# A change to a kernel

A Trainium2 kernel in Tile. Each change is traced through the code before it is run; then its result is given, and at the end why.

## The inputs

From the reference program:

~~~python
D_MODEL = 2048
BATCH = 1
SEQ = 256
DEPTH = 1
DEC_BATCH = 8
DEC_SEQ = 1
PAST_LEN = 2048
PAGE_SIZE = 128
GLA_HEADS = 4
GLA_DK = D_MODEL // 2
GLA_DV = D_MODEL
GLA_HK = GLA_DK // GLA_HEADS
GLA_HV = GLA_DV // GLA_HEADS
GLA_RANK = 16
GLA_GATE_NORM = 16.0
GLA_CHUNK = 64
CONV_DIM = D_MODEL // 2
CONV_K = 3
N_MEM = 256
MEM_HEADS = 4
MEM_DIM = D_MODEL // 2
MEM_HD = MEM_DIM // MEM_HEADS
D_FF = ((8 * D_MODEL // 3) + 127) // 128 * 128
FFN_CONV_K = 3
DN_ALPHA = (2 * DEPTH) ** 0.25
DN_BETA = (8 * DEPTH) ** -0.25
LN_EPS = 1e-5
RMS_EPS = 1e-6
SPLITS = (GLA_DK, GLA_DK, GLA_DV, GLA_DV, GLA_RANK, CONV_DIM, CONV_DIM, CONV_DIM, MEM_DIM, D_MODEL, D_MODEL, D_MODEL)
IN_COLS = sum(SPLITS)
SPLIT_POINTS = tuple(int(s) for s in np.cumsum(SPLITS)[:-1])
kernel_name = 'hybrid_gla_shortconv_memxattn_deepnorm_step'
~~~

The reference program's inputs, by name, type and shape:

~~~text
x_prompt: float32 [1, 256, 2048]
x_sample: float32 [8, 1, 2048]
mem_prompt: float32 [1, 256, 2048]
cache_mem_k: float32 [1, 8, 256, 4, 256]
cache_mem_v: float32 [1, 8, 256, 4, 256]
state_gla: float32 [1, 8, 4, 256, 512]
state_conv: float32 [1, 8, 2, 1024]
state_ffn_conv: float32 [1, 8, 2, 5504]
w_in: float32 [1, 2048, 16400]
w_gla_a2: float32 [1, 16, 1024]
b_gla_a2: float32 [1, 1024]
g_gla_norm: float32 [1, 512]
w_gla_out: float32 [1, 2048, 2048]
w_conv: float32 [1, 3, 1024]
w_conv_out: float32 [1, 1024, 2048]
w_mem_k: float32 [1, 2048, 1024]
w_mem_v: float32 [1, 2048, 1024]
w_mem_out: float32 [1, 1024, 2048]
w_o: float32 [1, 2048, 2048]
ln1_g: float32 [1, 2048]
ln1_b: float32 [1, 2048]
w_ffn_gate: float32 [1, 2048, 5504]
w_ffn_up: float32 [1, 2048, 5504]
w_ffn_conv: float32 [1, 3, 5504]
b_ffn_conv: float32 [1, 5504]
w_ffn_down: float32 [1, 5504, 2048]
ln2_g: float32 [1, 2048]
ln2_b: float32 [1, 2048]
~~~

## The kernel

This version passes the check below. Parts that the changes do not touch are left out, as marked.

~~~python
import math
from contextlib import ExitStack
import concourse.bass as bass
import concourse.tile as tile
from concourse import mybir
from concourse.masks import make_identity
from concourse._compat import with_exitstack
F32 = mybir.dt.float32
F32R = mybir.dt.float32r
I32 = mybir.dt.int32
AF = mybir.ActivationFunctionType
ALU = mybir.AluOpType
AX = mybir.AxisListType
PSUM = bass.MemoryType.PSUM
P = 128
NP = 256
NS = 8
NT = NP + NS
D = 2048
DFF = 5504
H = 4
HK = 256
HV = 512
ALPHA = 2.0 ** 0.25
LN_EPS = 1e-5
RMS_EPS = 1e-6
Q0, K0, V0, G0, A0, CB0, CC0, CH0, MQ0, ZA0, ZB0, ZM0 = (
    0, 1024, 2048, 4096, 6144, 6160, 7184, 8208, 9232, 10256, 12304, 14352)
@with_exitstack
def layer_kernel(ctx, tc, x_prompt, x_sample, mem_prompt, cache_mem_k, cache_mem_v, state_gla, state_conv,
                 state_ffn_conv, w_in, w_gla_a2, b_gla_a2, g_gla_norm, w_gla_out, w_conv, w_conv_out, w_mem_k,
                 w_mem_v, w_mem_out, w_o, ln1_g, ln1_b, w_ffn_gate, w_ffn_up, w_ffn_conv, b_ffn_conv, w_ffn_down,
                 ln2_g, ln2_b, y_p, y_s, o_mk, o_mv, o_pgla, o_pconv, o_pffn, o_sgla, o_sconv, o_sffn):
    nc = tc.nc
    V, S, G, T = nc.vector, nc.scalar, nc.gpsimd, nc.tensor
    sb = ctx.enter_context(tc.tile_pool(name="sb", bufs=1))
    ps = ctx.enter_context(tc.tile_pool(name="ps", bufs=1, space=PSUM))
    dr = ctx.enter_context(tc.tile_pool(name="dr", bufs=1, space=bass.MemoryType.DRAM))
    uid = [0]
    def nm(base):
        uid[0] += 1
        return f"{base}_{uid[0]}"
    def big(dt=F32, shape=(P, 4, NT)):
        return sb.tile(list(shape), dt, tag="T4", bufs=17, name=nm("T4"))
    def g4(dt=F32, shape=(P, 4, NT)):
        return sb.tile(list(shape), dt, tag="G4", bufs=4, name=nm("G4"))
    def t2(dt=F32, shape=(P, 2, NT)):
        return sb.tile(list(shape), dt, tag="T2", bufs=8, name=nm("T2"))
    def s4(shape, dt=F32):
        return sb.tile(list(shape), dt, tag="S4", bufs=3, name=nm("S4"))
    def tiny(shape, dt=F32):
        return sb.tile(list(shape), dt, tag="tiny", bufs=8, name=nm("ty"))
    def small():
        return ps.tile([P, 512], F32, tag="sm", bufs=2, name=nm("sm"))
    xc, xs = [], []
    for c in range(4):
        t = big(F32, (P, 2, 512))
        for m in range(2):
            (nc.sync if m else S).dma_start(t[:, m], x_prompt[0, m * P:(m + 1) * P, c * 512:(c + 1) * 512])
        xc.append(t)
        if c % 2 == 0:
            xs.append(s4((NS, 1024)))
            S.dma_start(xs[-1], x_sample[:, 0, c * 512:c * 512 + 1024])
    ident = sb.tile([P, P], F32, name="ident")
    make_identity(nc, ident)
    ones = sb.tile([P, P], F32, name="ones")
    V.memset(ones, 1.0 / D)
    onesm = sb.tile([P, P], F32, name="onesm")
    V.memset(onesm, 1.0 / 512.0)
    epsc = sb.tile([P, 2], F32, name="epsc")
    V.memset(epsc[:, 0:1], RMS_EPS)
    V.memset(epsc[:, 1:2], LN_EPS)
    warm = small()
    for _ in range(9):
        T.matmul(warm[:, 0:P], ones, ones, start=True, stop=True)
    LEVELS = (1, 2, 4, 8, 16, 32, 64)
    NV = 8 + 16 + 16 + 24 + 4 + 32
    smask = sb.tile([P, NP], F32, name="smask")
    masks = sb.tile([P, len(LEVELS), P], F32, name="masks")
    strip = sb.tile([P, 2 * P], F32R, name="strip")
    hot64 = sb.tile([64, 32], F32R, name="hot64")
    hots = sb.tile([64, 2, 32], F32, name="hots")
    vcol = sb.tile([P, NV], F32, name="vcol")
    fcol = sb.tile([P, 172], F32, name="fcol")
    hot = lambda h, b: hot64[:, h * NS + b:h * NS + b + 1].to_broadcast([64, P])
    pick = lambda b: strip[:, P - b:2 * P - b]
    def constants():
        zs = t2(F32, (P, 2 * P))
# ... lines 89 to 91 left out
        for e in range(2):
            o = hots[:, e]
            G.memset(o, 1.0)
            G.affine_select(out=o, in_=o, pattern=[[-16, H], [-1, NS]], compare_op=ALU.is_equal, fill=0.0,
                            base=-8 * e, channel_multiplier=1)
        V.tensor_add(hot64, hots[:, 0], hots[:, 1])
# ... lines 98 to 109 left out
        pt = small()
        T.transpose(pt[:, 0:NV], vrow, ident[:NV, :NV])
        V.tensor_copy(vcol, pt[:, 0:NV])
        pt = small()
# ... lines 114 to 119 left out
        for li, l in enumerate(LEVELS):
# ... lines 121 to 137 left out
    def put(load, work):
        queue.append([load, work, None])
    def ahead(n):
        k = 0
        for it in queue:
            if it[0] is not None:
                it[2] = it[0]()
                it[0] = None
            if it[2] is not None:
                k += 1
            if k >= n:
                break
    def pop():
        ahead(1)
        it = queue.pop(0)
        it[1](it[2])
        ahead(2)
    gens = []
    def step():
        if gens and next(gens[0], None) is None:
            gens.pop(0)
    waiting = []
    def later(n, f):
        waiting.append((clock[0] + n, f))
    def due(all_=False):
        for it in [w for w in waiting if all_ or w[0] <= clock[0]]:
            waiting.remove(it)
            it[1]()
    def tick():
        clock[0] += 1
        due()
        step()
        if queue and clock[0] % clock[1] == 0:
            pop()
    def flush():
        while queue:
            pop()
        while waiting:
            due(True)
    def finish():
        while gens:
            step()
        while waiting:
            due(True)
    lead = [0]
    def granule(srcs, n, ncols):
        lead[0] += 1
        with tc.high_priority(offset=0 if lead[0] <= 8 else 700):
            st = sb.tile([P, n, ncols], F32, tag="ws", bufs=4, name=nm("ws"))
            for a, o in srcs:
                c = a.shape[-1]
                nc.sync.dma_start(st[:, :, o:o + c], a.rearrange("(k p) c -> p k c", p=P))
        with tc.high_priority(offset=450):
            wh = sb.tile([P, n, ncols], F32R, tag="wh", bufs=3, name=nm("wh"))
            wl = sb.tile([P, n, ncols], F32R, tag="wl", bufs=3, name=nm("wl"))
            S.copy(wh, st)
            V.tensor_sub(wl, st, wh.bitcast(F32))
        return wh, wl
    def group(srcs, nk, xh, xl, k0=0, gk=2):
        ncols = sum(c for _, _, c in srcs)
        nt = (ncols + P - 1) // P
        pts = [ps.tile([P, 512], F32, tag="mm", bufs=5, name=nm("mm")) for _ in range(nt)]
        for g in range(0, nk, gk):
            n = min(gk, nk - g)
            o, lst = 0, []
            for w, c0, c in srcs:
                lst.append((w[(k0 + g) * P:(k0 + g + n) * P, c0:c0 + c], o))
                o += c
            wh, wl = granule(lst, n, ncols)
            for j in range(nt):
                cs = slice(j * P, (j + 1) * P)
                for t in range(n):
                    kt = g + t
                    T.matmul(pts[j][:, :NT], wh[:, t, cs], xh(kt), start=(kt == 0), stop=False)
                    T.matmul(pts[j][:, :NT], wh[:, t, cs], xl(kt), start=False, stop=False)
                    T.matmul(pts[j][:, :NT], wl[:, t, cs], xh(kt), start=False, stop=(kt == nk - 1))
            tick()
        return [p[:, :NT] for p in pts]
    def split(dh, dl, src):
        S.copy(dh, src)
        V.tensor_sub(dl, src, dh.bitcast(F32))
    XH = sb.tile([P, 16, NT], F32R, tag="XH", name="XH")
    XL = sb.tile([P, 16, NT], F32R, tag="XL", name="XL")
    for kt in range(16):
        pt = small()
        for m in range(2):
            T.transpose(pt[:, m * P:(m + 1) * P], xc[kt // 4][:, m, kt % 4 * P:(kt % 4 + 1) * P], ident)
        T.transpose(pt[:, NP:NT], xs[kt // 8][:, kt % 8 * P:(kt % 8 + 1) * P], ident[:NS, :NS])
        split(XH[:, kt], XL[:, kt], pt[:, :NT])
    xh = lambda kt: XH[:, kt]
    xl = lambda kt: XL[:, kt]
    win = w_in[0]
    view = lambda tiles: (lambda kt: tiles[kt // 4][:, kt % 4])
    mqT = []
    qs = sb.tile([P, 2, H, 16], F32R, name="qs")
    for c in range(2):
        pm = group([(win, MQ0 + c * 512, 512)], 16, xh, xl)
        t = big()
        for j in range(4):
            (S.copy if j % 2 else V.tensor_copy)(t[:, j], pm[j])
        tv = t.rearrange("p (h d) t -> p d h t", d=2)[:, :, :, NP:NT]
        for d in range(2):
            a = qs[:, d, 2 * c:2 * c + 2]
            V.tensor_copy(a[:, :, 0:8], tv[:, d])
            V.tensor_sub(a[:, :, 8:16], tv[:, d], a[:, :, 0:8].bitcast(F32))
        mqT.append(t)
        if c == 0:
            constants()
            mc = []
            for e in range(4):
                t = big(F32, (P, 2, 512))
                G.dma_start(t, mem_prompt[0, :, e * 512:(e + 1) * 512].rearrange("(m p) c -> p m c", p=P))
                mc.append(t)
    qr = sb.tile([64, HK], F32R, name="qr")
    pt = small()
    for d in range(2):
        T.transpose(pt[0:64, d * P:(d + 1) * P], qs[:, d].rearrange("p h c -> p (h c)").bitcast(F32), ident)
    V.tensor_copy(qr, pt[0:64, 0:HK])
    mh = [big(F32R, (P, 4, NP)) for _ in range(4)]
    ml = [big(F32R, (P, 4, NP)) for _ in range(4)]
    for k2_ in range(8):
        pt = small()
        kt = 2 * k2_
        for a in range(2):
            for m in range(2):
                T.transpose(pt[:, (2 * a + m) * P:(2 * a + m + 1) * P],
                            mc[kt // 4][:, m, (kt % 4 + a) * P:(kt % 4 + a + 1) * P], ident)
        split(mh[kt // 4][:, kt % 4:kt % 4 + 2], ml[kt // 4][:, kt % 4:kt % 4 + 2],
              pt.rearrange("p (a t) -> p a t", a=2))
    ls = sb.tile([P, 2, 32], F32, name="ls")
    pS = sb.tile([P, 2, 32], F32, name="pS")
    omS = sb.tile([P, 8, NS], F32, name="omS")
    def key_unit(b, c):
        def load():
            kc = s4((P, 2, 512))
            nc.sync.dma_start(kc, cache_mem_k[0, b, :, 2 * c:2 * c + 2].rearrange("(t m) h d -> m t (h d)", m=P))
            return kc
        def work(kc):
            pb = small()
            for hh in range(2):
                T.matmul(pb[:, hh * HK:(hh + 1) * HK], hot(2 * c + hh, b), qr, start=True, stop=True)
            for hh in range(2):
                i = b * H + 2 * c + hh
                for m in range(2):
                    junk = t2(F32, (P, HK))
                    V.scalar_tensor_tensor(junk, kc[:, m, hh * HK:(hh + 1) * HK], 1.0, pb[:, hh * HK:(hh + 1) * HK],
                                           ALU.mult, ALU.mult, accum_out=ls[:, m, i:i + 1])
        put(load, work)
    def softmax_unit(_):
        pt = small()
        for m in range(2):
            T.transpose(pt[0:32, m * P:(m + 1) * P], ls[:, m], ident)
        mx = tiny((32, 4))
        V.tensor_reduce(mx[:, 0:1], pt[0:32, 0:NP], AX.X, ALU.max)
        V.tensor_scalar(mx[:, 1:2], mx[:, 0:1], -1.0 / 16.0, None, ALU.mult)
        pp = t2(F32, (32, NP))
        S.activation(pp, pt[0:32, 0:NP], AF.Exp, bias=mx[:, 1:2], scale=1.0 / 16.0, accum_out=mx[:, 2:3])
        V.reciprocal(mx[:, 3:4], mx[:, 2:3])
        V.tensor_scalar(pp, pp, mx[:, 3:4], None, ALU.mult)
        pt = small()
        for m in range(2):
            T.transpose(pt[:, m * 32:(m + 1) * 32], pp[:, m * P:(m + 1) * P], ident[:32, :32])
        V.tensor_copy(pS, pt[:, 0:64].rearrange("p (m c) -> p m c", m=2))
    def sum_rows(accs, b, z, dst):
        zh, zl = t2(F32R, (P, 512)), t2(F32R, (P, 512))
        S.copy(zh, z)
        V.tensor_sub(zl, z, zh.bitcast(F32))
        def product():
            if b == 0:
                accs[0] = ps.tile([P, 512], F32, tag="acc", bufs=1, name=nm("acc"))
            T.matmul(accs[0], pick(b), zh, start=(b == 0), stop=False)
            T.matmul(accs[0], pick(b), zl, start=False, stop=(b == NS - 1))
            if b == NS - 1:
                r = t2(F32, (NS, 512))
                S.copy(r, accs[0][0:NS])
                later(1, lambda: turn(r))
        def turn(r):
            pt = small()
            for j in range(4):
                T.transpose(pt[:, j * NS:(j + 1) * NS], r[:, j * P:(j + 1) * P], ident[:NS, :NS])
            V.tensor_copy(dst, pt[:, 0:4 * NS].rearrange("p (j b) -> p j b", j=4))
        later(1, product)
    vacc = [None]
    def value_unit(b, c):
        def load():
            vc = s4((P, 2, 512))
            nc.sync.dma_start(vc, cache_mem_v[0, b, :, 2 * c:2 * c + 2].rearrange("(t m) h d -> m t (h d)", m=P))
            return vc
        def work(vc):
            z = t2(F32, (P, 512))
            for hh in range(2):
                i = b * H + 2 * c + hh
                ds = slice(hh * HK, (hh + 1) * HK)
                S.activation(z[:, ds], vc[:, 0, ds], AF.Copy, scale=pS[:, 0, i:i + 1])
                V.scalar_tensor_tensor(z[:, ds], vc[:, 1, ds], pS[:, 1, i:i + 1], z[:, ds], ALU.mult, ALU.add)
            sum_rows(vacc, b, z, omS[:, 4 * c:4 * c + 4])
        put(load, work)
    for b in range(NS):
        for c in range(2):
            key_unit(b, c)
    clock[1] = 2
    mtok = {}
    for name, w, dst in (("k", w_mem_k[0], o_mk), ("v", w_mem_v[0], o_mv)):
        mt_ = [big(F32, (P, 1024)) for _ in range(2)]
        for c in range(2):
            pts = [ps.tile([P, 512], F32, tag="mm", bufs=5, name=nm("mm")) for _ in range(2)]
# ... lines 344 to 411 left out
    aT = sb.tile([16, NT], F32, name="aT")
# ... lines 413 to 415 left out
    qks = sb.tile([P, 2, H, 2, NS], F32, name="qks")
    eas = sb.tile([P, H, 2, NS], F32, name="eas")
    vs = sb.tile([P, 4, H, 16], F32R, name="vs")
    spill = dr.tile([H, P, 1536], F32, name="spill")
    o_heads = []
    def head(h, q, k, vf):
        la = t2()
        mn = t2()
        for kt in range(2):
# ... lines 425 to 428 left out
        S.activation(la, la, AF.Exp, scale=-1.0)
        S.activation(la, la, AF.Ln, bias=1.0)
        V.tensor_sub(la, mn, la)
        S.activation(eas[:, h], la[:, :, NP:NT], AF.Exp, scale=1.0 / 16.0)
        yield 1
        L = t2(F32, (P, 2, NP))
        for kt in range(2):
            V.tensor_tensor_scan(L[:, kt], smask, la[:, kt, 0:NP], 0.0, ALU.mult, ALU.add)
        L4 = L.rearrange("p k (c t) -> p (k c) t", t=64)
        Lc = L.rearrange("p k (c t) -> p k c t", t=64)
        D1 = t2(F32, (P, 2, NP))
        D4 = D1.rearrange("p k (c t) -> p (k c) t", t=64)
        Dc = D1.rearrange("p k (c t) -> p k c t", t=64)
        V.tensor_sub(D4, L4[:, :, 63:64].to_broadcast([P, 8, 64]), L4)
        Tc = lambda c: Lc[:, :, c, 63:64]
        sc = t2(F32, (P, 3, P))
        intra = sc[:, 0:3:2, :]
        def gram(a, b, blocks):
            pg = small()
            for i, (s0, t0) in enumerate(blocks):
                for kt in range(2):
                    T.matmul(pg[:, i * P:(i + 1) * P], a[:, kt, s0:s0 + P], b[:, kt, t0:t0 + P],
                             start=(kt == 0), stop=(kt == 1))
            return pg
        yield 1
        DIAG = ((0, 0), (P, P))
        pg = gram(k, q, DIAG)
        V.tensor_tensor(intra, pg[:, 0:256].rearrange("p (i t) -> p i t", t=P),
                        ident.unsqueeze(1).to_broadcast([P, 2, P]), ALU.mult)
        pending = []
        def level(li, E):
            pg = gram(E, E, DIAG)
            V.copy_predicated(intra, masks[:, li].unsqueeze(1).to_broadcast([P, 2, P]).bitcast(I32),
                              pg[:, 0:256].rearrange("p (i t) -> p i t", t=P))
        for li, l in enumerate(LEVELS):
            E = t2(F32, (P, 2, NP))
            if l < 64:
                Lv = L.rearrange("p k (b w) -> p (k b) w", w=2 * l)
                Ev = E.rearrange("p k (b w) -> p (k b) w", w=2 * l)
                ref = Lv[:, :, l - 1:l].to_broadcast([P, 2 * NP // (2 * l), l])
                G.tensor_tensor(Ev[:, :, 0:l], ref, Lv[:, :, 0:l], ALU.subtract)
                G.tensor_tensor(Ev[:, :, l:2 * l], Lv[:, :, l:2 * l], ref, ALU.subtract)
                S.activation(E, E, AF.Exp, scale=1.0 / 16.0)
            else:
                Ec = E.rearrange("p k (c t) -> p (k c) t", t=64)
                S.activation(Ec[:, 0::2], D4[:, 0::2], AF.Exp, scale=1.0 / 16.0)
                S.activation(Ec[:, 1::2], L4[:, 1::2], AF.Exp, scale=1.0 / 16.0)
            Eb = E.rearrange("p k (b w) -> p k b w", w=2 * l)
            kb = k[:, :, 0:NP].rearrange("p k (b w) -> p k b w", w=2 * l)
            qb = q[:, :, 0:NP].rearrange("p k (b w) -> p k b w", w=2 * l)
            V.tensor_mul(Eb[:, :, :, 0:l], Eb[:, :, :, 0:l], kb[:, :, :, 0:l])
            V.tensor_mul(Eb[:, :, :, l:2 * l], Eb[:, :, :, l:2 * l], qb[:, :, :, l:2 * l])
            pending.append((li, E))
            if li:
                level(*pending.pop(0))
            yield 1
        E = t2(F32, (P, 2, NP))
        RD = t2(F32, (P, 2, NP))
        Rc = RD.rearrange("p k (c t) -> p k c t", t=64)
        Ec = E.rearrange("p k (c t) -> p k c t", t=64)
        T23 = tiny((P, 2, 1))
        bc = lambda a: a.to_broadcast([P, 2, 64])
        G.tensor_tensor(T23, Tc(2), Tc(3), ALU.add)
        G.tensor_tensor(Ec[:, :, 0], Dc[:, :, 0], bc(Tc(1)), ALU.add)
        G.tensor_copy(Ec[:, :, 1], Dc[:, :, 1])
        G.tensor_copy(Ec[:, :, 2], Lc[:, :, 2])
        G.tensor_tensor(Ec[:, :, 3], Lc[:, :, 3], bc(Tc(2)), ALU.add)
        G.tensor_tensor(RD[:, :, 0:P], E[:, :, 0:P], T23.to_broadcast([P, 2, P]), ALU.add)
        G.tensor_tensor(Rc[:, :, 2], Dc[:, :, 2], bc(Tc(3)), ALU.add)
        G.tensor_copy(Rc[:, :, 3], Dc[:, :, 3])
        S.activation(E, E, AF.Exp, scale=1.0 / 16.0)
        V.tensor_mul(E[:, :, 0:P], E[:, :, 0:P], k[:, :, 0:P])
        V.tensor_mul(E[:, :, P:NP], E[:, :, P:NP], q[:, :, P:NP])
        level(*pending.pop(0))
        yield 1
        pg = gram(E, E, ((0, P),))
        V.tensor_copy(sc[:, 1], pg[:, 0:P])
        S.activation(RD, RD, AF.Exp, scale=1.0 / 16.0)
        V.tensor_mul(RD, RD, k[:, :, 0:NP])
        yield 1
        vt = big(F32, (P, 2, 512))
        for st in range(2):
            pt = small()
            for j in range(4):
                T.transpose(pt[:, j * P:(j + 1) * P], vf[:, j, st * P:(st + 1) * P], ident)
            (S.copy if st else V.tensor_copy)(vt[:, st], pt)
        yield 1
        kd = t2(F32, (P, 2, NP))
        pt = small()
        for st in range(2):
            for kt in range(2):
                T.transpose(pt[:, (2 * st + kt) * P:(2 * st + kt + 1) * P], RD[:, kt, st * P:(st + 1) * P], ident)
        V.tensor_copy(kd, pt.rearrange("p (s k) -> p s k", s=2))
        G.dma_start(spill[h, :, 0:1024], vt.rearrange("p s v -> p (s v)"))
        G.dma_start(spill[h, :, 1024:1536], kd.rearrange("p s v -> p (s v)"))
        yield 1
        oh = o_heads[h]
        for j in range(4):
            pt = small()
            T.matmul(pt[:, 0:NP], vt[:, 0, j * P:(j + 1) * P], sc[:, 0:2].rearrange("p a b -> p (a b)"),
                     start=True, stop=False)
            T.matmul(pt[:, P:NP], vt[:, 1, j * P:(j + 1) * P], sc[:, 2], start=False, stop=True)
            (S.copy if j % 2 else V.tensor_copy)(oh[:, j, 0:NP], pt[:, 0:NP])
    def final_state(h):
        vt = s4((P, 2, 512))
        kd = t2(F32, (P, 2, NP))
        nc.sync.dma_start(vt.rearrange("p s v -> p (s v)"), spill[h, :, 0:1024])
        nc.sync.dma_start(kd.rearrange("p s v -> p (s v)"), spill[h, :, 1024:1536])
        sfin = g4(F32, (P, 2, 512))
        for kt in range(2):
            pt = small()
            for st in range(2):
                T.matmul(pt, kd[:, st, kt * P:(kt + 1) * P], vt[:, st], start=(st == 0), stop=(st == 1))
            S.copy(sfin[:, kt], pt)
        G.dma_start(o_pgla[0, 0, h].rearrange("(k p) v -> p k v", p=P), sfin)
    def step_unit(h, b):
        def load():
            sg = s4((P, 2, 512))
            nc.sync.dma_start(sg, state_gla[0, b, h].rearrange("(k p) v -> p k v", p=P))
            return sg
        def work(sg):
            pb = small()
            T.matmul(pb, hot(h, b), vr, start=True, stop=True)
            for kt in range(2):
                S.activation(sg[:, kt], sg[:, kt], AF.Copy, scale=eas[:, h, kt, b:b + 1])
                V.scalar_tensor_tensor(sg[:, kt], pb, qks[:, 1, h, kt, b:b + 1], sg[:, kt], ALU.mult, ALU.add)
            G.dma_start(o_sgla[0, b, h].rearrange("(k p) v -> p k v", p=P), sg)
            z = t2(F32, (P, 512))
            S.activation(z, sg[:, 0], AF.Copy, scale=qks[:, 0, h, 0, b:b + 1])
            V.scalar_tensor_tensor(z, sg[:, 1], qks[:, 0, h, 1, b:b + 1], z, ALU.mult, ALU.add)
            sum_rows(vacc, b, z, o_heads[h][:, :, NP:NT])
        put(load, work)
    for pair in range(2):
        pq = group([(win, Q0 + pair * 512, 512)], 16, xh, xl)
        q2 = big()
        for j in range(4):
            S.activation(q2[:, j], pq[j], AF.Copy, scale=1.0 / 16.0)
        pk = group([(win, K0 + pair * 512, 512)], 16, xh, xl)
        k2 = big()
        for j in range(4):
# ... lines 569 to 584 left out
    vr = sb.tile([64, 512], F32R, name="vr")
    pt = small()
# ... lines 587 to 594 left out
    for c in range(4):
# ... lines 596 to 599 left out
        pm = group([(w_mem_out[0], c * 512, 512)], 8, view(omh), view(oml))
# ... lines 601 to 603 left out
        merged.append(m)
    def dwconv(acc, z, st, w0, w1, w2, bias=None):
        if bias is None:
            S.activation(acc, z, AF.Copy, scale=w2)
        else:
            S.activation(acc, z, AF.Identity, scale=w2, bias=bias)
        V.scalar_tensor_tensor(acc[:, 1:NP], z[:, 0:NP - 1], w1, acc[:, 1:NP], ALU.mult, ALU.add)
        V.scalar_tensor_tensor(acc[:, 2:NP], z[:, 0:NP - 2], w0, acc[:, 2:NP], ALU.mult, ALU.add)
        V.scalar_tensor_tensor(acc[:, NP:NT], st[:, 1:16:2], w1, acc[:, NP:NT], ALU.mult, ALU.add)
        V.scalar_tensor_tensor(acc[:, NP:NT], st[:, 0:16:2], w0, acc[:, NP:NT], ALU.mult, ALU.add)
    def last_rows(z, n, c0, o_p, o_s):
        pt = small()
        for j in range(n):
            T.transpose(pt[0:10, j * P:(j + 1) * P], z[:, j], ident)
        r = t2(F32, (10, n * P))
        V.tensor_copy(r, pt[0:10, 0:n * P])
        G.dma_start(o_p[0, 0, :, c0:c0 + n * P], r[0:2])
        G.dma_start(o_s[0, :, 1, c0:c0 + n * P], r[2:10])
    def past(src, c0, n):
        r = t2(F32, (16, n * P))
        G.dma_start(r, src[0, :, :, c0:c0 + n * P].rearrange("b j c -> (b j) c"))
        def turn():
            pt = small()
            for j in range(n):
                T.transpose(pt[:, j * 16:(j + 1) * 16], r[:, j * P:(j + 1) * P], ident[:16, :16])
            t = sb.tile([P, n, 16], F32, tag="past", bufs=2, name=nm("past"))
            V.tensor_copy(t, pt[:, 0:16 * n].rearrange("p (j c) -> p j c", j=n))
            return t
        return turn
# ... lines 633 to 663 left out
        pm = group([(w_conv_out[0], c * 512, 512)], 8, view(uh), view(ul))
# ... lines 665 to 675 left out
        pt = small()
# ... lines 677 to 680 left out
    for h in range(H):
# ... lines 682 to 687 left out
        for j in range(4):
            S.activation(sg[:, j], pg[j], AF.Silu)
            V.tensor_mul(o[:, j], o[:, j], sg[:, j])
            split(a[:, j], b[:, j], o[:, j])
        gh.append(a)
        gl.append(b)
    mgh, mgl = [], []
    for c in range(4):
        pz = group([(win, ZA0 + c * 512, 512)], 16, xh, xl)
        sg = g4()
        for j in range(4):
            S.activation(sg[:, j], pz[j], AF.Sigmoid)
        pm = group([(w_gla_out[0], c * 512, 512)], 16, view(gh), view(gl))
        a, b = big(F32R), big(F32R)
        for j in range(4):
            V.tensor_mul(sg[:, j], sg[:, j], pm[j])
            V.tensor_add(sg[:, j], merged[c][:, j], sg[:, j])
            split(a[:, j], b[:, j], sg[:, j])
        mgh.append(a)
        mgl.append(b)
    def residual(c, hi, lo):
        r = big()
        G.tensor_tensor(r, hi[:, 4 * c:4 * c + 4].bitcast(F32), lo[:, 4 * c:4 * c + 4].bitcast(F32), ALU.add)
        return r
    rs = []
    shift = t2(F32, (P, NT))
    acc = t2(F32, (P, 2, NT))
    p1 = p2 = None
    for c in range(4):
        r = residual(c, XH, XL)
        if c:
            V.scalar_tensor_tensor(r, r, ALPHA, shift.unsqueeze(1).to_broadcast([P, 4, NT]), ALU.mult, ALU.subtract)
        po = group([(w_o[0], c * 512, 512)], 16, view(mgh), view(mgl))
        rs.append(r)
        sq = g4()
        if c == 3:
            p1, p2 = small(), small()
            T.matmul(p1[:, :NT], ones, acc[:, 0], start=True, stop=False)
            T.matmul(p2[:, :NT], ones, acc[:, 1], start=True, stop=False)
        for j in range(4):
            if c == 0:
                V.scalar_tensor_tensor(r[:, j], r[:, j], ALPHA, po[j], ALU.mult, ALU.add)
            else:
                V.tensor_add(r[:, j], r[:, j], po[j])
            if c:
# ... lines 733 to 736 left out
        if c == 0:
            sr = t2(F32, (P, NT))
            V.tensor_reduce(sr, r.rearrange("p k t -> p t k"), AX.X, ALU.add)
            pt = small()
            T.matmul(pt[:, :NT], onesm, sr, start=True, stop=True)
            V.tensor_copy(shift, pt[:, :NT])
            V.tensor_tensor(r, r, shift.unsqueeze(1).to_broadcast([P, 4, NT]), ALU.subtract)
            S.square(sq, r)
        if c < 3:
            for i, a in enumerate((r, sq)):
                if c == 0:
                    V.tensor_reduce(acc[:, i], a.rearrange("p k t -> p t k"), AX.X, ALU.add)
                else:
                    sr = t2(F32, (P, NT))
                    V.tensor_reduce(sr, a.rearrange("p k t -> p t k"), AX.X, ALU.add)
                    V.tensor_add(acc[:, i], acc[:, i], sr)
    mu = t2(F32, (P, NT))
    var = t2(F32, (P, NT))
    S.square(mu, p1[:, :NT])
    V.tensor_tensor(var, p2[:, :NT], mu, ALU.subtract)
    S.activation(var, var, AF.Sqrt, bias=epsc[:, 1:2])
    V.reciprocal(var, var)
    V.tensor_tensor(mu, p1[:, :NT], var, ALU.mult)
    X1H = sb.tile([P, 16, NT], F32R, tag="XH", name="X1H")
    X1L = sb.tile([P, 16, NT], F32R, tag="XL", name="X1L")
    for kt in range(16):
        r = rs[kt // 4][:, kt % 4]
        V.tensor_mul(r, r, var)
        V.tensor_sub(r, r, mu)
        S.activation(r, r, AF.Identity, scale=l1g_c(kt), bias=l1b_c(kt))
        split(X1H[:, kt], X1L[:, kt], r)
    for h in range(H):
        final_state(h)
    x1h = lambda kt: X1H[:, kt]
    x1l = lambda kt: X1L[:, kt]
    wg, wu, wd = w_ffn_gate[0], w_ffn_up[0], w_ffn_down[0]
    fs = [(a, min(4, t1 - a)) for t0, t1 in ((0, 24), (24, 43)) for a in range(t0, t1, 4)]
    pasts = {0: past(state_ffn_conv, 0, 4)}
    r2 = []
    yst = [sb.tile([P, 7, 6], F32, name=f"yst{i}") for i in range(2)]
    YT = GB = None
    for t0, t1 in ((0, 24), (24, 43)):
        hh_, hl_ = [], []
        for a in range(t0, t1, 4):
            n = min(4, t1 - a)
            pg = group([(wg, a * P, n * P)], 16, x1h, x1l)
            st = pasts.pop(a)()
            hg = g4(F32, (P, n, NT))
            hc = g4(F32, (P, n, NT))
            for j in range(n):
                S.copy(hg[:, j], pg[j])
            for j in range(n):
                i = a + j
# ... lines 790 to 792 left out
            if nx:
                pasts[nx[0][0]] = past(state_ffn_conv, nx[0][0] * P, nx[0][1])
            pu = group([(wu, a * P, n * P)], 16, x1h, x1l)
            last_rows(hg[:, :, NP - 2:NT], n, a * P, o_pffn, o_sffn)
            u, w = big(F32R, (P, n, NT)), big(F32R, (P, n, NT))
            for j in range(n):
                V.tensor_mul(hc[:, j], hc[:, j], pu[j])
            for j in range(n):
                split(u[:, j], w[:, j], hc[:, j])
            hh_.append(u)
            hl_.append(w)
        for c in range(4):
            if t0 == 0:
                r2.append(residual(c, X1H, X1L))
            elif c == 0:
                YT = sb.tile([P, 2, D], F32, tag="XH", name="YT")
                GB = sb.tile([P, 2, D], F32, tag="XL", name="GB")
                nc.sync.dma_start(GB[:, 0], ln2_g.to_broadcast([P, D]))
                nc.sync.dma_start(GB[:, 1], ln2_b.to_broadcast([P, D]))
                rS = t2(F32, (P, 2, P))
                sS = t2(F32, (P, 2, P))
            pd = group([(wd, c * 512, 512)], t1 - t0, view(hh_), view(hl_), k0=t0)
            r = r2[c]
            if t0 == 0:
                for j in range(4):
                    V.scalar_tensor_tensor(r[:, j], r[:, j], ALPHA, pd[j], ALU.mult, ALU.add)
                continue
            cs = slice(c * 512, (c + 1) * 512)
            pts = [small() for _ in range(2)]
            for j in range(4):
                V.tensor_tensor(r[:, j], r[:, j], pd[j], ALU.add)
                V.tensor_copy(rS[:, 0, 4 * c + j:P:16], r[:, j, NP:NT])
                for i in range(2):
                    T.transpose(pts[i][:, j * P:(j + 1) * P], r[:, j, i * P:(i + 1) * P], ident)
                    if c == 3:
                        V.bn_stats(yst[i][:, 3 + j], pts[i][:, j * P:(j + 1) * P])
            for i in range(2):
                if c < 3:
                    V.bn_stats(yst[i][:, c], pts[i])
                S.copy(YT[:, i, cs], pts[i])
    r16 = lambda a: a.rearrange("p (b k) -> p b k", b=NS)
    cst = lambda a: a.unsqueeze(2).to_broadcast([P, NS, 16])
    sv = tiny((P, 4, NS))
    for e in range(2):
        pt = small()
        T.matmul(pt[:, 0:P], ones, rS[:, 0] if e == 0 else sS[:, 0], start=True, stop=True)
        V.tensor_reduce(sv[:, e], pt[:, 0:P].rearrange("p (b k) -> p b k", b=NS), AX.X, ALU.add)
        if e == 0:
            V.tensor_tensor(r16(rS[:, 1]), r16(rS[:, 0]), cst(sv[:, 0]), ALU.subtract)
            S.square(sS[:, 0], rS[:, 1])
    S.activation(sv[:, 2], sv[:, 1], AF.Sqrt, bias=epsc[:, 1:2])
    V.reciprocal(sv[:, 2], sv[:, 2])
    V.tensor_tensor(r16(rS[:, 1]), r16(rS[:, 1]), cst(sv[:, 2]), ALU.mult)
    ck = lambda a: a.unsqueeze(1).to_broadcast([P, NS, 16])
    V.tensor_tensor(r16(rS[:, 1]), r16(rS[:, 1]), ck(vcol[:, 68:84]), ALU.mult)
    V.tensor_tensor(r16(rS[:, 1]), r16(rS[:, 1]), ck(vcol[:, 84:100]), ALU.add)
    pt = small()
    T.transpose(pt[:, 0:P], rS[:, 1], ident)
    S.copy(sS[:, 1], pt[:, 0:P])
    S.dma_start(y_s.rearrange("b l (k f) -> (b l k) f", f=P), sS[:, 1])
    mv = tiny((P, 2, 4))
    for i in range(2):
        V.bn_aggr(mv[:, i, 0:2], yst[i].rearrange("p a b -> p (a b)"))
    S.activation(mv[:, :, 2:3], mv[:, :, 1:2], AF.Sqrt, bias=epsc[:, 1:2])
    V.reciprocal(mv[:, :, 2:3], mv[:, :, 2:3])
    for c in range(4):
        cs = slice(c * 512, (c + 1) * 512)
        for i in range(2):
            y = YT[:, i, cs]
            V.scalar_tensor_tensor(y, y, mv[:, i, 0:1], GB[:, 0, cs], ALU.subtract, ALU.mult)
            if i == 0:
                V.scalar_tensor_tensor(y, y, mv[:, i, 2:3], GB[:, 1, cs], ALU.mult, ALU.add)
            else:
                S.activation(y, y, AF.Copy, scale=mv[:, i, 2:3])
                G.tensor_tensor(y, y, GB[:, 1, cs], ALU.add)
            nc.sync.dma_start(y_p[0, i * P:(i + 1) * P, cs], y)
_INS = ['x_prompt', 'x_sample', 'mem_prompt', 'cache_mem_k', 'cache_mem_v', 'state_gla', 'state_conv',
        'state_ffn_conv', 'w_in', 'w_gla_a2', 'b_gla_a2', 'g_gla_norm', 'w_gla_out', 'w_conv', 'w_conv_out',
        'w_mem_k', 'w_mem_v', 'w_mem_out', 'w_o', 'ln1_g', 'ln1_b', 'w_ffn_gate', 'w_ffn_up', 'w_ffn_conv',
        'b_ffn_conv', 'w_ffn_down', 'ln2_g', 'ln2_b']
_OUTS = [(1, 256, 2048), (8, 1, 2048), (1, 1, 256, 4, 256), (1, 1, 256, 4, 256), (1, 1, 4, 256, 512),
         (1, 1, 2, 1024), (1, 1, 2, 5504), (1, 8, 4, 256, 512), (1, 8, 2, 1024), (1, 8, 2, 5504)]
def kernel(**inputs):
    import numpy as _np
    import concourse.bacc as _bacc
    import concourse.tile as _tile
    from concourse import mybir as _mybir
    from concourse.bass_utils import run_bass_kernel_spmd as _run
    nc = _bacc.Bacc("TRN2", target_bir_lowering=False, num_devices=1)
    arrays, args = {}, []
    for name in _INS:
        a = _np.ascontiguousarray(inputs[name])
        arrays[f"in_{name}_dram"] = a
        args.append(nc.dram_tensor(f"in_{name}_dram", a.shape, _mybir.dt.from_np(a.dtype), kind="ExternalInput").ap())
    for i, shape in enumerate(_OUTS):
        args.append(nc.dram_tensor(f"out_{i}_dram", shape, _mybir.dt.float32, kind="ExternalOutput").ap())
    with _tile.TileContext(nc) as tc:
        layer_kernel(tc, *args)
    r = _run(nc, [arrays], core_ids=[0])
    return tuple(r.results[0][f"out_{i}_dram"] for i in range(len(_OUTS)))
~~~

## The check

Each version is built for the chip and then run in the instruction-level simulator with its race detector on. The run must end, and the outputs must be finite and agree with the reference within bounds. A version can fail by a data race, a semaphore race, a deadlock, NaN or inf, wrong values, a read of memory that it has not written, or a refusal by the build. The simulator fills memory that was never written with NaN and refuses most reads of bytes that still belong to an earlier tile. Tile gives a tile its slot at its first write; tiles of one tag take their slots in the order in which the code first writes them, while other ready work may be reordered; a deadlock over slots is found when the kernel is built.

## Change 1, to the kernel above

~~~diff
--- before.py
+++ after.py
@@ -7,7 +7,7 @@
 from concourse._compat import with_exitstack
 F32 = mybir.dt.float32
 F32R = mybir.dt.float32r
-I32 = mybir.dt.int32
+I8 = mybir.dt.int8
 AF = mybir.ActivationFunctionType
 ALU = mybir.AluOpType
 AX = mybir.AxisListType
@@ -41,11 +41,11 @@
         uid[0] += 1
         return f"{base}_{uid[0]}"
     def big(dt=F32, shape=(P, 4, NT)):
-        return sb.tile(list(shape), dt, tag="T4", bufs=17, name=nm("T4"))
+        return sb.tile(list(shape), dt, tag="T4", bufs=16, name=nm("T4"))
     def g4(dt=F32, shape=(P, 4, NT)):
         return sb.tile(list(shape), dt, tag="G4", bufs=4, name=nm("G4"))
     def t2(dt=F32, shape=(P, 2, NT)):
-        return sb.tile(list(shape), dt, tag="T2", bufs=8, name=nm("T2"))
+        return sb.tile(list(shape), dt, tag="T2", bufs=11, name=nm("T2"))
     def s4(shape, dt=F32):
         return sb.tile(list(shape), dt, tag="S4", bufs=3, name=nm("S4"))
     def tiny(shape, dt=F32):
@@ -53,7 +53,7 @@
     def small():
         return ps.tile([P, 512], F32, tag="sm", bufs=2, name=nm("sm"))
     xc, xs = [], []
-    for c in range(4):
+    def load_x(c):
         t = big(F32, (P, 2, 512))
         for m in range(2):
             (nc.sync if m else S).dma_start(t[:, m], x_prompt[0, m * P:(m + 1) * P, c * 512:(c + 1) * 512])
@@ -61,6 +61,7 @@
         if c % 2 == 0:
             xs.append(s4((NS, 1024)))
             S.dma_start(xs[-1], x_sample[:, 0, c * 512:c * 512 + 1024])
+    load_x(0)
     ident = sb.tile([P, P], F32, name="ident")
     make_identity(nc, ident)
     ones = sb.tile([P, P], F32, name="ones")
@@ -76,7 +77,7 @@
     LEVELS = (1, 2, 4, 8, 16, 32, 64)
     NV = 8 + 16 + 16 + 24 + 4 + 32
     smask = sb.tile([P, NP], F32, name="smask")
-    masks = sb.tile([P, len(LEVELS), P], F32, name="masks")
+    masks = sb.tile([P, len(LEVELS), P], I8, name="masks")
     strip = sb.tile([P, 2 * P], F32R, name="strip")
     hot64 = sb.tile([64, 32], F32R, name="hot64")
     hots = sb.tile([64, 2, 32], F32, name="hots")
@@ -187,13 +188,13 @@
             for a, o in srcs:
                 c = a.shape[-1]
                 nc.sync.dma_start(st[:, :, o:o + c], a.rearrange("(k p) c -> p k c", p=P))
-        with tc.high_priority(offset=450):
+        with tc.high_priority(offset=0 if lead[0] <= 8 else 450):
             wh = sb.tile([P, n, ncols], F32R, tag="wh", bufs=3, name=nm("wh"))
             wl = sb.tile([P, n, ncols], F32R, tag="wl", bufs=3, name=nm("wl"))
             S.copy(wh, st)
             V.tensor_sub(wl, st, wh.bitcast(F32))
         return wh, wl
-    def group(srcs, nk, xh, xl, k0=0, gk=2):
+    def group(srcs, nk, xh, xl, k0=0, gk=2, before=None):
         ncols = sum(c for _, _, c in srcs)
         nt = (ncols + P - 1) // P
         pts = [ps.tile([P, 512], F32, tag="mm", bufs=5, name=nm("mm")) for _ in range(nt)]
@@ -204,6 +205,8 @@
                 lst.append((w[(k0 + g) * P:(k0 + g + n) * P, c0:c0 + c], o))
                 o += c
             wh, wl = granule(lst, n, ncols)
+            if before is not None:
+                before(g, n)
             for j in range(nt):
                 cs = slice(j * P, (j + 1) * P)
                 for t in range(n):
@@ -218,12 +221,20 @@
         V.tensor_sub(dl, src, dh.bitcast(F32))
     XH = sb.tile([P, 16, NT], F32R, tag="XH", name="XH")
     XL = sb.tile([P, 16, NT], F32R, tag="XL", name="XL")
-    for kt in range(16):
-        pt = small()
-        for m in range(2):
-            T.transpose(pt[:, m * P:(m + 1) * P], xc[kt // 4][:, m, kt % 4 * P:(kt % 4 + 1) * P], ident)
-        T.transpose(pt[:, NP:NT], xs[kt // 8][:, kt % 8 * P:(kt % 8 + 1) * P], ident[:NS, :NS])
-        split(XH[:, kt], XL[:, kt], pt[:, :NT])
+    def turn_x(g, n):
+        if g in (0, 2, 4):
+            load_x(len(xc))
+        if g + 2 >= 16:
+            return
+        for kt in range(g + 2 if g else 0, g + 4):
+            turn_x1(kt)
+    def turn_x1(kt):
+        if True:
+            pt = small()
+            for m in range(2):
+                T.transpose(pt[:, m * P:(m + 1) * P], xc[kt // 4][:, m, kt % 4 * P:(kt % 4 + 1) * P], ident)
+            T.transpose(pt[:, NP:NT], xs[kt // 8][:, kt % 8 * P:(kt % 8 + 1) * P], ident[:NS, :NS])
+            split(XH[:, kt], XL[:, kt], pt[:, :NT])
     xh = lambda kt: XH[:, kt]
     xl = lambda kt: XL[:, kt]
     win = w_in[0]
@@ -231,7 +242,7 @@
     mqT = []
     qs = sb.tile([P, 2, H, 16], F32R, name="qs")
     for c in range(2):
-        pm = group([(win, MQ0 + c * 512, 512)], 16, xh, xl)
+        pm = group([(win, MQ0 + c * 512, 512)], 16, xh, xl, before=None if c else turn_x)
         t = big()
         for j in range(4):
             (S.copy if j % 2 else V.tensor_copy)(t[:, j], pm[j])
@@ -310,13 +321,13 @@
             if b == NS - 1:
                 r = t2(F32, (NS, 512))
                 S.copy(r, accs[0][0:NS])
-                later(1, lambda: turn(r))
+                later(2, lambda: turn(r))
         def turn(r):
             pt = small()
             for j in range(4):
                 T.transpose(pt[:, j * NS:(j + 1) * NS], r[:, j * P:(j + 1) * P], ident[:NS, :NS])
             V.tensor_copy(dst, pt[:, 0:4 * NS].rearrange("p (j b) -> p j b", j=4))
-        later(1, product)
+        later(3, product)
     vacc = [None]
     def value_unit(b, c):
         def load():
@@ -458,7 +469,7 @@
         pending = []
         def level(li, E):
             pg = gram(E, E, DIAG)
-            V.copy_predicated(intra, masks[:, li].unsqueeze(1).to_broadcast([P, 2, P]).bitcast(I32),
+            V.copy_predicated(intra, masks[:, li].unsqueeze(1).to_broadcast([P, 2, P]),
                               pg[:, 0:256].rearrange("p (i t) -> p i t", t=P))
         for li, l in enumerate(LEVELS):
             E = t2(F32, (P, 2, NP))
@@ -479,7 +490,7 @@
             V.tensor_mul(Eb[:, :, :, 0:l], Eb[:, :, :, 0:l], kb[:, :, :, 0:l])
             V.tensor_mul(Eb[:, :, :, l:2 * l], Eb[:, :, :, l:2 * l], qb[:, :, :, l:2 * l])
             pending.append((li, E))
-            if li:
+            if li > 1:
                 level(*pending.pop(0))
             yield 1
         E = t2(F32, (P, 2, NP))
@@ -501,6 +512,7 @@
         V.tensor_mul(E[:, :, P:NP], E[:, :, P:NP], q[:, :, P:NP])
         level(*pending.pop(0))
         yield 1
+        level(*pending.pop(0))
         pg = gram(E, E, ((0, P),))
         V.tensor_copy(sc[:, 1], pg[:, 0:P])
         S.activation(RD, RD, AF.Exp, scale=1.0 / 16.0)
@@ -529,11 +541,13 @@
                      start=True, stop=False)
             T.matmul(pt[:, P:NP], vt[:, 1, j * P:(j + 1) * P], sc[:, 2], start=False, stop=True)
             (S.copy if j % 2 else V.tensor_copy)(oh[:, j, 0:NP], pt[:, 0:NP])
-    def final_state(h):
+    def unspill(h):
         vt = s4((P, 2, 512))
         kd = t2(F32, (P, 2, NP))
         nc.sync.dma_start(vt.rearrange("p s v -> p (s v)"), spill[h, :, 0:1024])
         nc.sync.dma_start(kd.rearrange("p s v -> p (s v)"), spill[h, :, 1024:1536])
+        return vt, kd
+    def final_state(h, vt, kd):
         sfin = g4(F32, (P, 2, 512))
         for kt in range(2):
             pt = small()
@@ -717,6 +731,8 @@
         r = residual(c, XH, XL)
         if c:
             V.scalar_tensor_tensor(r, r, ALPHA, shift.unsqueeze(1).to_broadcast([P, 4, NT]), ALU.mult, ALU.subtract)
+        if c == 3:
+            parts = [unspill(h) for h in range(2)]
         po = group([(w_o[0], c * 512, 512)], 16, view(mgh), view(mgl))
         rs.append(r)
         sq = g4()
@@ -766,14 +782,16 @@
         S.activation(r, r, AF.Identity, scale=l1g_c(kt), bias=l1b_c(kt))
         split(X1H[:, kt], X1L[:, kt], r)
     for h in range(H):
-        final_state(h)
+        if h + 2 < H:
+            parts.append(unspill(h + 2))
+        final_state(h, *parts[h])
     x1h = lambda kt: X1H[:, kt]
     x1l = lambda kt: X1L[:, kt]
     wg, wu, wd = w_ffn_gate[0], w_ffn_up[0], w_ffn_down[0]
     fs = [(a, min(4, t1 - a)) for t0, t1 in ((0, 24), (24, 43)) for a in range(t0, t1, 4)]
     pasts = {0: past(state_ffn_conv, 0, 4)}
     r2 = []
-    yst = [sb.tile([P, 7, 6], F32, name=f"yst{i}") for i in range(2)]
+    yst = [sb.tile([P, 5, 6], F32, name=f"yst{i}") for i in range(2)]
     YT = GB = None
     for t0, t1 in ((0, 24), (24, 43)):
         hh_, hl_ = [], []
@@ -818,18 +836,22 @@
                     V.scalar_tensor_tensor(r[:, j], r[:, j], ALPHA, pd[j], ALU.mult, ALU.add)
                 continue
             cs = slice(c * 512, (c + 1) * 512)
+            if c == 3:
+                S.activation(sS[:, 0, 0:2], epsc, AF.Sqrt)
             pts = [small() for _ in range(2)]
+            last = [ps.tile([P, 512], F32, tag="mm", bufs=5, name=nm("lst")) for _ in range(2)] if c == 3 else pts
             for j in range(4):
                 V.tensor_tensor(r[:, j], r[:, j], pd[j], ALU.add)
                 V.tensor_copy(rS[:, 0, 4 * c + j:P:16], r[:, j, NP:NT])
                 for i in range(2):
-                    T.transpose(pts[i][:, j * P:(j + 1) * P], r[:, j, i * P:(i + 1) * P], ident)
-                    if c == 3:
-                        V.bn_stats(yst[i][:, 3 + j], pts[i][:, j * P:(j + 1) * P])
+                    T.transpose((last if j == 3 else pts)[i][:, j * P:(j + 1) * P], r[:, j, i * P:(i + 1) * P], ident)
+                if c == 3 and j >= 2:
+                    for i in range(2):
+                        V.bn_stats(yst[i][:, 1 + j], pts[i][:, 0:3 * P] if j == 2 else last[i][:, 3 * P:])
             for i in range(2):
                 if c < 3:
                     V.bn_stats(yst[i][:, c], pts[i])
-                S.copy(YT[:, i, cs], pts[i])
+                    S.copy(YT[:, i, cs], pts[i])
     r16 = lambda a: a.rearrange("p (b k) -> p b k", b=NS)
     cst = lambda a: a.unsqueeze(2).to_broadcast([P, NS, 16])
     sv = tiny((P, 4, NS))
@@ -855,17 +877,30 @@
         V.bn_aggr(mv[:, i, 0:2], yst[i].rearrange("p a b -> p (a b)"))
     S.activation(mv[:, :, 2:3], mv[:, :, 1:2], AF.Sqrt, bias=epsc[:, 1:2])
     V.reciprocal(mv[:, :, 2:3], mv[:, :, 2:3])
-    for c in range(4):
+    V.scalar_tensor_tensor(mv[:, :, 3:4], mv[:, :, 0:1], -1.0, mv[:, :, 2:3], ALU.mult, ALU.mult)
+    def normed(i, c):
         cs = slice(c * 512, (c + 1) * 512)
-        for i in range(2):
-            y = YT[:, i, cs]
-            V.scalar_tensor_tensor(y, y, mv[:, i, 0:1], GB[:, 0, cs], ALU.subtract, ALU.mult)
-            if i == 0:
-                V.scalar_tensor_tensor(y, y, mv[:, i, 2:3], GB[:, 1, cs], ALU.mult, ALU.add)
+        y = YT[:, i, cs]
+        g, b = GB[:, 0, cs], GB[:, 1, cs]
+        parts = [(y, y, cs)] if c < 3 else [(y[:, 0:3 * P], pts[i][:, 0:3 * P], None), (y[:, 3 * P:], last[i][:, 3 * P:], None)]
+        if i == 1 and c < 2:
+            S.activation(y, y, AF.Identity, scale=mv[:, i, 2:3], bias=mv[:, i, 3:4])
+            G.tensor_tensor(y, y, g, ALU.mult)
+            G.tensor_tensor(y, y, b, ALU.add)
+        else:
+            o = 0
+            for d, a, _ in parts:
+                n = d.shape[-1]
+                V.scalar_tensor_tensor(d, a, mv[:, i, 0:1], g[:, o:o + n], ALU.subtract, ALU.mult)
+                o += n
+            if i == 1:
+                S.activation(y, y, AF.Copy, scale=mv[:, i, 2:3])
+                G.tensor_tensor(y, y, b, ALU.add)
             else:
-                S.activation(y, y, AF.Copy, scale=mv[:, i, 2:3])
-                G.tensor_tensor(y, y, GB[:, 1, cs], ALU.add)
-            nc.sync.dma_start(y_p[0, i * P:(i + 1) * P, cs], y)
+                V.scalar_tensor_tensor(y, y, mv[:, i, 2:3], b, ALU.mult, ALU.add)
+        nc.sync.dma_start(y_p[0, i * P:(i + 1) * P, cs], y)
+    for i, c in ((1, 0), (1, 1), (1, 3), (1, 2), (0, 3), (0, 0), (0, 1), (0, 2)):
+        normed(i, c)
 _INS = ['x_prompt', 'x_sample', 'mem_prompt', 'cache_mem_k', 'cache_mem_v', 'state_gla', 'state_conv',
         'state_ffn_conv', 'w_in', 'w_gla_a2', 'b_gla_a2', 'g_gla_norm', 'w_gla_out', 'w_conv', 'w_conv_out',
         'w_mem_k', 'w_mem_v', 'w_mem_out', 'w_o', 'ln1_g', 'ln1_b', 'w_ffn_gate', 'w_ffn_up', 'w_ffn_conv',
~~~

### Trace

1. The hunks, in order.
- `I32` becomes `I8`; `masks` is int8 and `copy_predicated` loses its bitcast.
- Tag T4 goes from 17 to 16 slots, tag T2 from 8 to 11.
- The x loads become `load_x(c)`; `load_x(0)` is issued at once (T4, S4).
- `granule` priority changes; `group` gains `before`; `turn_x` writes `XH`/`XL` inside the first group (tag sm).
- `sum_rows`: `product` is delayed 3 ticks, `turn` 2 (T2, acc).
- `head`: levels lag by two, with one more `level` after the loop.
- `unspill` is split from `final_state` and issued two heads ahead (S4, T2).
- `yst` shrinks from 7 to 5 rows; a `Sqrt` into `sS[:, 0, 0:2]` is added; two `last` tiles (tag mm) appear at c = 3; the copy `pts` to `YT` is dropped at c = 3.
- `normed(i, c)` reads `pts`/`last` directly for c = 3 and uses a new `mv[:, :, 3:4]`.

2. `turn_x`. Is every `XH[:, kt]` written before its matmul, and every `xc`, `xs` loaded first? g = 0: `load_x(1)`, kt 0..3, matmuls use 0, 1. g = 2: `load_x(2)` (also `xs[1]`), kt 4, 5 from `xc[1]`. g = 4: `load_x(3)`, kt 6, 7. g = 6: kt 8, 9 from `xc[2]`, `xs[1]`. g = 12: kt 14, 15 from `xc[3]`. g = 14: `g + 2 >= 16` returns, and matmuls use 14, 15. All sixteen are written once, ahead of use. The group holds 4 of 5 mm slots, and each `pt` is freed by its `split`.

3. `masks` as int8. The lines of `constants` that write it are left out. The printed read is a broadcast predicate of shape [P, 2, P]; the Trainium skill does not say which predicate dtypes are allowed. No finding rests on it.

4. Space. A T4 slot is 4·264·4 = 4224 B, a T2 slot 2112 B. The change is −4224 + 6336 for the tags, −2688 for `masks` (3584 to 896), −128 for `yst` (two slots, each 192 to 128 with the padding to 32 B): a net fall of about 700 B per partition.

5. Do 16 T4 slots suffice? FFN half (0, 24): six `u`, six `w`, four `r2` give 16; `rs` was last read by the `X1H` splits. Second half: 4 + 10 = 14. In the `w_gla_out` loop `gh`, `gl`, `merged` hold 12; c = 0 peaks at 14, c = 1 at 15, c = 2 at 16. At c = 3 the count would be 17, but `a`, `b` are first written after `pm[0]` finishes, and the last readers of `gh`, `gl` are the matmuls of `pm`, which need neither `a` nor `b`, so slots come free. The head and conv phases are partly left out; the printed peaks fit exactly.

6. Levels. Seven entries are appended. `li > 1` pops at li = 2..6, five pops; the existing call after the loop and the new one make seven. The last `level` precedes the `oh` matmuls that read `sc`. One more `E` stays live, against three more T2 slots.

7. `sum_rows`. Every `product` gets the same delay, so b runs 0..7 in order, and the `S.copy(r, accs[0][0:NS])` of b = 7 is traced before the next b = 0 allocates `acc`. `flush` and `finish` loop `while waiting: due(True)`, which drains the nested `turn`. Where they are called is left out.

8. `unspill`. `vt` of heads 0, 1 take S4 slots at c = 3; h = 0 adds head 2, three of three. At h = 1 head 3 needs the slot of head 0, released by the matmuls of `final_state(0)`, traced earlier and dependent only on `vt`, `kd`, sm and G4. The `parts` inside `normed` is local.

9. c = 3 of the second FFN half, tag mm. `pd` holds 4 slots, `last` wants 2, 5 exist. `last[i]` is first written at j = 3, after `V.tensor_tensor(r[:, j], r[:, j], pd[j], ...)` has read `pd[0..3]`, so slots are free. `yst` rows: 0..2 from c < 3, row 3 (j = 2) from `pts[i][:, 0:384]`, row 4 (j = 3) from `last[i][:, 384:]`; five rows, 2048 columns, each from written bytes. `sS[:, 0, 0:2]` reads `epsc`, set at the top, and is overwritten by `S.square(sS[:, 0], rS[:, 1])`.

10. `normed` values. `mv[:, :, 3:4]` = −mean·rstd, so `Identity` with scale rstd gives (y − mean)·rstd, then g and b. The other branch gives (a − mean)·g·rstd + b; for c = 3 the parts cover `y[:, 0:384]` and `y[:, 384:]`, each with one PSUM input on VectorE. GpSimd touches only `YT` and `GB` in SBUF. The arithmetic agrees.

11. Lifetime of `pts` at c = 3. `pts = [small() for _ in range(2)]` takes both slots of tag sm (`bufs=2`). Before the change the last reader was `S.copy(YT[:, i, cs], pts[i])`; it now sits under `if c < 3`. The last readers are the `scalar_tensor_tensor` in `normed(1, 3)` and `normed(0, 3)`, each taking `mv[:, i, 0:1]`. Between them the code has `pt = small()` and `T.matmul(pt[:, 0:P], ones, rS[:, 0] ...)` for e = 0. That matmul needs an sm slot, so it must follow one of the two `normed(·, 3)` calls.

12. Can the scheduler move `normed(·, 3)` ahead? By data, `mv` comes from `V.bn_aggr(mv[:, i, 0:2], yst[i]...)` and needs nothing from the sample path. But `sv = tiny((P, 4, NS))` and `mv = tiny((P, 2, 4))` share tag "tiny", and tiles of one tag are first written in code order. The first write of `sv` is `V.tensor_reduce(sv[:, e], pt[:, 0:P]...)` at e = 0, traced before `bn_aggr`. The chain is:
- the e = 0 matmul waits for an sm slot;
- the slot waits for `normed(1, 3)` or `normed(0, 3)`;
- both wait for `bn_aggr`, the first write of `mv`;
- `bn_aggr` waits for the first write of `sv`;
- that reduce reads the `pt` of the e = 0 matmul.
The eight tiny slots do not help, since the constraint is order, not room. No other reader frees `pts[0]` or `pts[1]`, so the cycle is closed.

13. Weighing. Steps 2, 4, 6 and 8 to 10 close on printed lines, and steps 5 and 7 as far as the lines are printed, with the T4 count exactly at its limit and the writes to `masks` unseen. Steps 11 and 12 give a cycle over sm slots that holds on every schedule obeying the tag order, and such a cycle is found when the kernel is built, before any value or race could show. The forecast is a deadlock reported at build, at the e = 0 matmul after the FFN loop.

Verdict before the run: it deadlocks (chance of passing: 12 in 100).

### Result

The version deadlocked.

~~~text
DeadlockException: Deadlock detected!
Tile sm_3081_23068 (needed by I-23069, InstMatmult from kernel.py::860) is waiting for a slot of tag 'sm' of pool 'ps' (bufs=2); all of that tag's slots are held by sm_3076_23043, sm_3077_23044.
If the tiles on a line above must be live at the same time, raise bufs= for their tag or give some of them another tag.
  line 924, in kernel: with _tile.TileContext(nc) as tc:
~~~

## Trying a fix

Steps 11 and 12 found this fault: sm_3081_23068, wanted by I-23069 at line 860, is the `pt` of e = 0, and sm_3076_23043 and sm_3077_23044 are the `pts` of c = 3, held on both slots of sm until `normed`.

~~~diff
--- before.py
+++ after.py
@@ -839,5 +839,5 @@
             if c == 3:
                 S.activation(sS[:, 0, 0:2], epsc, AF.Sqrt)
-            pts = [small() for _ in range(2)]
+            pts = [ps.tile([P, 512], F32, tag="mm", bufs=5, name=nm("mm")) if c == 3 else small() for _ in range(2)]
             last = [ps.tile([P, 512], F32, tag="mm", bufs=5, name=nm("lst")) for _ in range(2)] if c == 3 else pts
             for j in range(4):
~~~

At c = 3 nothing is left on sm beyond its short uses, so the e = 0 matmul finds a slot. On mm, `pts[0]` takes the fifth slot and `pts[1]` that of `pd[0]`, read just before; `last` takes those of `pd[1]` and `pd[2]`. Four long holders fit in five, no later `group` needs the tag, and PSUM stays at 5 + 2 + 1 banks. The unseen writes of `masks` and an uneven `bn_stats` split remain as smaller risks. Chance of passing: 88 in 100.

The patched version passed the check.

The run confirms that both sm slots were the fault and that 16 T4 slots, 5 mm banks and the int8 `masks` pass together; no hunk was tested alone, and the patched version was not run on a chip. The patch cures the fault for the check. Every part of the change stays: `normed` still reads `pts` directly. The printed code shows no second place with this slip.

## Why change 1 failed

The rule is the check's: tiles of one tag are first written in the order in which the code writes them. In tag tiny it puts the first write of `sv` before that of `mv`. In tag sm a tile keeps its slot until its last reader is done, so the two `pts` hold both slots until `normed` has read them. Before the change, `S.copy(YT[:, i, cs], pts[i])` ran at c = 3 as well and was the last reader of each `pts[i]`, so neither slot waited for `mv`.

On a chip. The build stops while the instructions are being ordered, so no program exists and nothing reaches a chip.

The trace in hindsight. The forecast was right. Step 11 decided it, and the message reports that wait. Step 12's link through tag tiny follows the check's stated rule; the message does not print it, but no other printed dependency makes `bn_aggr` wait for the e = 0 matmul.

The patched version differs from the failing one only in where `pts` is taken at c = 3. For the simulator its pass therefore also settles the int8 `masks` of step 3, the 16 T4 slots of step 5, the delays of step 7 and the S4 count of step 8, as they stand together. Steps 3, 5 and 7 rested partly on left-out lines. The trace named no second fault, and none showed.

To carry over. When a change drops a PSUM evacuation and lets later code read the PSUM tile directly, count the slots of its tag. Check whether a tile of that tag allocated in between feeds those later readers, by data or by the first-write order of a shared tag.
